# A change to a kernel

A Trainium2 kernel in Tile. Each change is traced through the code before it is run; then its result is given, and at the end why.

## The inputs

From the reference program:

~~~python
D_MODEL = 1024
BATCH = 1
SEQ = 512
DEPTH = 1
N_MEM = 256
RMS_EPS = 1e-6
GN_EPS = 1e-5
ATT_HEADS = 8
ATT_HEAD_DIM = 64
ATT_WIDTH = ATT_HEADS * ATT_HEAD_DIM
ROT_DIM = ATT_HEAD_DIM // 4
ROPE_THETA = 500000.0
DILATED_PATTERNS = ((128, 1), (512, 4), (2048, 16))
RET_HEADS = 4
RET_HEAD_DIM = 128
RET_WIDTH = RET_HEADS * RET_HEAD_DIM
RET_CHUNK = 128
RET_ROPE_THETA = 10000.0
MIX_WIDTH = ATT_WIDTH + RET_WIDTH
IN_PROJ_WIDTH = 3 * ATT_WIDTH + 4 * RET_WIDTH
XATT_HEADS = 4
XATT_HEAD_DIM = D_MODEL // XATT_HEADS
FFN_HIDDEN = -(-(8 * D_MODEL) // (3 * 256)) * 256
kernel_name = "hymba_dilated_retention_hybrid_layer"
_drawn_inputs = setup_inputs
def setup_inputs(seed: int = 0) -> dict:
    key = jax.random.key(seed)
    ks = jax.random.split(key, 20)
    def w(k, shape, fan_in):
        return jax.random.normal(k, shape, jnp.float32) * (fan_in ** -0.5)
    def gain(k, n):
        return 1.0 + 0.05 * jax.random.normal(k, (DEPTH, n), jnp.float32)
    return {
        "x": jax.random.normal(ks[0], (BATCH, SEQ, D_MODEL), jnp.float32),
        "mem": jax.random.normal(ks[1], (BATCH, N_MEM, D_MODEL), jnp.float32),
        "pre_mix_g": gain(ks[2], D_MODEL),
        "post_mix_g": gain(ks[3], D_MODEL),
        "w_in": w(ks[4], (DEPTH, D_MODEL, IN_PROJ_WIDTH), D_MODEL),
        "attn_gn_g": gain(ks[5], ATT_WIDTH),
        "ret_gn_g": gain(ks[6], RET_WIDTH),
        "w_out": w(ks[7], (DEPTH, MIX_WIDTH, D_MODEL), MIX_WIDTH),
        "pre_mem_g": gain(ks[8], D_MODEL),
        "post_mem_g": gain(ks[9], D_MODEL),
        "mem_norm_g": gain(ks[10], D_MODEL),
        "w_q_mem": w(ks[11], (DEPTH, D_MODEL, D_MODEL), D_MODEL),
        "w_kv_mem": w(ks[12], (DEPTH, D_MODEL, 2 * D_MODEL), D_MODEL),
        "w_o_mem": w(ks[13], (DEPTH, D_MODEL, D_MODEL), D_MODEL),
        "pre_ffn_g": gain(ks[14], D_MODEL),
        "post_ffn_g": gain(ks[15], D_MODEL),
        "w_gate_up": w(ks[16], (DEPTH, D_MODEL, 2 * FFN_HIDDEN), D_MODEL),
        "w_down": w(ks[17], (DEPTH, FFN_HIDDEN, D_MODEL), FFN_HIDDEN),
    }
def setup_inputs(seed=0):
    import zlib
    import numpy as np
    out = dict(_drawn_inputs(seed))
    spreads = {}
    factors = {'ret_gn_g': 2.731}
    for name, (base, spread) in spreads.items():
        noise = np.random.default_rng([zlib.crc32(name.encode()), seed]).standard_normal(out[name].shape)
        drawn = base * np.exp(spread * noise) if base else spread * noise
        out[name] = __import__('jax').numpy.asarray(drawn.astype(out[name].dtype))
    for name, factor in factors.items():
        out[name] = (out[name] * factor).astype(out[name].dtype)
    return out
~~~

## The kernel

This version passes the check below. Parts that the changes do not touch are left out, as marked.

~~~python
import math
from contextlib import ExitStack
import numpy as np
import concourse.bass as bass
import concourse.tile as tile
from concourse import mybir
from concourse.masks import make_identity
from concourse._compat import with_exitstack
F32 = mybir.dt.float32
F32R = mybir.dt.float32r
BF16 = mybir.dt.bfloat16
I32 = mybir.dt.int32
AF = mybir.ActivationFunctionType
ALU = mybir.AluOpType
AX = mybir.AxisListType
P = 128
D = 1024
S = 512
NM = 256
KT = D // P
TB = S // P
AH, AD = 8, 64
RH, RD = 4, 128
ROT = 16
XH, XD = 4, 256
FF = 2816
FT = FF // P
EPS = 1e-6
GN_EPS = 1e-5
PATTERNS = ((128, 1), (512, 4), (2048, 16))
NEG = -1.0e30
@with_exitstack
def hybrid_layer(ctx, tc, t, out):
    nc = tc.nc
    cp = ctx.enter_context(tc.tile_pool(name="cp", bufs=1))
    up = ctx.enter_context(tc.tile_pool(name="up", bufs=23))
    wk = ctx.enter_context(tc.tile_pool(name="wk", bufs=4))
    sm = ctx.enter_context(tc.tile_pool(name="sm", bufs=4))
    psp = ctx.enter_context(tc.tile_pool(name="psp", bufs=8, space=bass.MemoryType.PSUM))
    cnt = [0]
    def uname(p):
        cnt[0] += 1
        return f"{p}{cnt[0]}"
    def bank(name):
        return psp.tile([P, 512], F32, tag="ps", name=uname(name))
    def unit(name, dt=F32):
        return up.tile([P, 2048], dt, tag="u", name=uname(name))
    def pair(name):
        return unit(name + "h", F32R), unit(name + "l", F32R)
    def work(name):
        return wk.tile([P, 512], F32, tag="w2k", name=uname(name))
    def row(name):
        return wk.tile([P, D], F32, tag="w4k", name=uname(name), bufs=2)
    def junk():
        return wk.tile([P, D], BF16, tag="junk", name=uname("junk"), bufs=1)
    def small(shape, name):
        big = math.prod(shape[1:]) > 8
        return sm.tile(shape, F32, tag="big" if big else "tiny", name=uname(name), bufs=2 if big else 32)
    def cut(pr, *idx):
        return pr[0][idx], pr[1][idx]
    def part(pr, c0, n):
        return pr[0][:, c0:c0 + n], pr[1][:, c0:c0 + n]
    def mm3(o, sta, mov, start, stop):
        (sh, sl), (mh, ml) = sta, mov
        nc.tensor.matmul(o, lhsT=sh, rhs=mh, start=start, stop=False)
        nc.tensor.matmul(o, lhsT=sh, rhs=ml, start=False, stop=False)
        nc.tensor.matmul(o, lhsT=sl, rhs=mh, start=False, stop=stop)
    def split(src, hi, lo, scale=None):
        if scale is None:
            nc.scalar.copy(hi, src)
            nc.vector.tensor_sub(lo, src, hi.bitcast(F32))
        else:
            nc.scalar.mul(hi, src, scale)
            nc.vector.scalar_tensor_tensor(lo, src, scale, hi.bitcast(F32), op0=ALU.mult, op1=ALU.subtract)
    chunks = [(name, i) for name, idx in (
        ("w_in", range(14)), ("w_kv", range(8)), ("w_out", (2, 3, 0, 1)), ("w_q", range(4)), ("w_o", range(4)),
        ("w_gu", range(FT)), ("w_dn", range(FT // 2))) for i in idx]
    loaded = {}
    def load(pieces=1, swap=False):
        key = chunks.pop(0)
        src = t[key[0]][key[1]]
        raw = unit("raw")
        w = pair("w")
        n = 2048 // pieces
        for i in range(pieces):
            c = slice(i * n, (i + 1) * n)
            nc.sync.dma_start(raw[:, c], src[:, c])
        n = 2048 // max(2, pieces)
        for i in range(max(2, pieces)):
            c = slice(i * n, (i + 1) * n)
            if swap and i == 0:
                nc.vector.tensor_copy(w[0][:, c], raw[:, c])
                nc.vector.tensor_sub(w[1][:, c], raw[:, c], w[0][:, c].bitcast(F32))
            else:
                split(raw[:, c], w[0][:, c], w[1][:, c])
        loaded[key] = w
    def take(name, i, ahead=2):
        while (name, i) not in loaded:
            load()
        while chunks and len(loaded) - 1 < ahead:
            load()
        return loaded.pop((name, i))
    def ahead(name, i):
        while (name, i) in chunks:
            load()
    def rsqrt(v, n, name, e=None):
        e = e or nc.vector
        y = small([P, n], name + "y")
        w = small([P, n], name + "w")
        if n == 1:
            nv = small([P, 1], name + "n")
            e.tensor_scalar(y.bitcast(I32), v.bitcast(I32), -0.5, 1597463007.0, op0=ALU.mult, op1=ALU.add)
            e.tensor_scalar_mul(nv, v, -0.5)
            for _ in range(3):
                e.tensor_scalar(w, y, y, nv, op0=ALU.mult, op1=ALU.mult)
                e.tensor_scalar(y, w, 1.5, y, op0=ALU.add, op1=ALU.mult)
            return y
        nc.vector.tensor_scalar(y.bitcast(I32), v.bitcast(I32), -0.5, 1597463007.0, op0=ALU.mult, op1=ALU.add)
        for _ in range(3):
            nc.vector.tensor_mul(w, y, y)
            nc.vector.scalar_tensor_tensor(w, w, -0.5, v, op0=ALU.mult, op1=ALU.mult)
            nc.vector.scalar_tensor_tensor(y, w, 1.5, y, op0=ALU.add, op1=ALU.mult)
        return y
    def row_rstd(rows, n, width, name, eps=EPS, e=None):
        ss = small([P, n], name + "s")
        for i, r in enumerate(rows):
            nc.scalar.activation(junk()[:, :width], r, AF.Square, accum_out=ss[:, i:i + 1])
        v = small([P, n], name + "v")
        (e or nc.vector).tensor_scalar(v, ss, 1.0 / width, eps, op0=ALU.mult, op1=ALU.add)
        return rsqrt(v, n, name, e)
    def load_rows(name):
        x = [unit("x") for _ in range(2)]
        for i in range(2):
            nc.sync.dma_start(x[i].rearrange("p (b d) -> p b d", b=2),
                              t["x"][i * 256:(i + 1) * 256, :].rearrange("(b p) d -> p b d", p=P))
        return [x[b // 2][:, (b % 2) * D:(b % 2 + 1) * D] for b in range(TB)]
    def load_gain(name):
        g = wk.tile([P, D], F32, tag="g", name=uname("g"), bufs=2)
        src = t[name]
        nc.sync.dma_start(g, bass.AP(tensor=src.tensor, offset=src.offset, ap=[[0, P], [1, D]]))
        return g
    def bcast_row(col, n, dst):
        ps = bank("bc")
        for b in range(n):
            dg = wk.tile([P, P], F32, tag="diag", name=uname("diag"), bufs=1)
            nc.vector.tensor_scalar_mul(dg, ident, col[:, b:b + 1])
            nc.tensor.matmul(ps[:, b * P:(b + 1) * P], lhsT=ones, rhs=dg, start=True, stop=True)
        nc.vector.tensor_copy(dst, ps[:, :n * P])
    gT = cp.tile([P, 3, KT], F32, name="gT")
    nc.scalar.dma_start(gT, t["gT"])
    hT = [pair("hT") for _ in range(2)]
    def hx(k, c0, n):
        return part(hT[k // 4], (k % 4) * S + c0, n)
    def load_xT(k, between=None):
        raw = work("xraw")
        nc.sync.dma_start(raw, t["xT"][:, k, :])
        if between:
            between()
        split(raw, *hx(k, 0, S), gT[:, 0, k:k + 1])
    ident = cp.tile([P, P], F32, name="ident")
    ones = cp.tile([P, P], F32, name="ones")
    nc.gpsimd.memset(ones, 1.0)
    make_identity(nc, ident)
    nc.scalar.mul(junk()[:, :1], ones[:, :1], ones[:, :1])
    load_xT(0, lambda: load(4, True))
    load_xT(1)
    load_xT(2)
    load_xT(3)
    load(2)
    for k in range(4, KT):
        load_xT(k)
    load()
    x = load_rows("x")
    load()
    w_rqk = [take("w_in", i, 0) for i in range(4)]
    rope = unit("rope").rearrange("p (c s) -> p c s", c=4)
    nc.sync.dma_start(rope, t["rope"])
    warm = bank("warm")
    for _ in range(10):
        nc.tensor.matmul(warm[:, :P], lhsT=ones, rhs=ones, start=True, stop=True)
    rqT, rkT = unit("rqT"), unit("rkT")
    pss = [bank("rqk") for _ in range(8)]
    def rqk(f, k):
        w = w_rqk[k // 2]
        mm3(pss[f], part(w, (k % 2) * D + f * P, P), hx(k, 0, S), k == 0, k == KT - 1)
    for k in range(4):
        for f in range(8):
            rqk(f, k)
    ahead("w_in", 4)
    rstd0 = row_rstd(x, TB, D, "r0")
    rbc = None
    for f in range(8):
        for k in range(4, KT):
            rqk(f, k)
        ps = pss[f]
        if rbc is None:
            sc = work("sc")
            nc.scalar.copy(sc, ps)
            ps = sc
            pss[0] = None
            rbc = work("rbc")
            bcast_row(rstd0, TB, rbc)
            for i in range(4):
                nc.gpsimd.tensor_mul(rope[:, i, :], rope[:, i, :], rbc)
        dst = (rqT if f % 2 == 0 else rkT)[:, (f // 2) * S:(f // 2 + 1) * S]
        t1, t2 = work("t1"), work("t2")
        nc.vector.tensor_mul(t1, ps, rope[:, 0, :])
        nc.vector.tensor_mul(t2[0:64], ps[64:128], rope[64:128, 1, :])
        nc.vector.tensor_mul(t2[64:128], ps[0:64], rope[0:64, 1, :])
        nc.gpsimd.tensor_add(dst, t1, t2)
    w_rqk.clear()
    def tok_proj(c0, name, evict):
        ws = []
        def one(b):
            if b == 0:
                ws[:] = [take("w_in", c0, 1), take("w_in", c0 + 1, 2)]
            ps = bank(name)
            for k in range(KT):
                mm3(ps, hx(k, b * P, P), part(ws[k // 4], (k % 4) * 512, 512), k == 0, k == KT - 1)
            if b == TB - 1:
                ws.clear()
            evict(b, ps)
        return [lambda b=b: one(b) for b in range(TB)]
    rv, rg = unit("rv"), unit("rg")
    def evict_rv(b, ps):
        nc.scalar.mul(rv[:, b * 512:(b + 1) * 512], ps, rstd0[:, b:b + 1])
    def evict_rg(b, ps):
        nc.scalar.activation(rg[:, b * 512:(b + 1) * 512], ps, AF.Silu, scale=rstd0[:, b:b + 1])
    for f in tok_proj(4, "rv", evict_rv):
        f()
    rtab = unit("rtab")
    nc.sync.dma_start(rtab[:, :2 * 512], t["rtab"])
    decay, xi = (rtab[:, i * 512:(i + 1) * 512].rearrange("p (h s) -> p h s", h=RH) for i in range(2))
    zeta = cp.tile([P, RH], F32, name="zeta")
    nc.sync.dma_start(zeta, t["zeta"])
    lmask = cp.tile([P, S], F32, name="lmask")
    nc.sync.dma_start(lmask, t["lmask"])
# ... lines 238 to 241 left out
    def yx(k, c0, n):
        return part(yT[k // 4], (k % 4) * S + c0, n)
    def y_transposed(src, k):
        if k // 4 not in yT:
            yT[k // 4] = pair("yT")
        ps = bank("yt")
        for b in range(TB):
            c = b * 512 + (k % 4) * P
            nc.tensor.transpose(ps[:, b * P:(b + 1) * P], src[:, c:c + P], ident)
        split(ps, *yx(k, 0, S), gT[:, 2, k:k + 1])
    inn, key, state = {}, {}, {}
    def ret_inner(h):
        u = unit("ret")
        inn[h] = u
        ps, kt = bank("inn"), bank("kt")
        for c in range(TB):
            s0 = slice(h * S + c * P, h * S + (c + 1) * P)
            nc.tensor.matmul(ps[:, c * P:(c + 1) * P], lhsT=rkT[:, s0], rhs=rqT[:, s0], start=True, stop=True)
        for c in range(TB - 1):
            nc.tensor.transpose(kt[:, c * P:(c + 1) * P], rkT[:, h * S + c * P:h * S + (c + 1) * P], ident)
        nc.vector.tensor_mul(u[:, :512].rearrange("p (c s) -> p c s", c=TB), ps.rearrange("p (c s) -> p c s", c=TB),
                             decay[:, h, None, :].to_broadcast([P, TB, P]))
        nc.scalar.mul(u[:, 512:896], kt[:, :384], zeta[:, h:h + 1])
        nc.gpsimd.tensor_mul(u[:, 896:1280].rearrange("p (c s) -> p c s", c=TB - 1),
                             rqT[:, h * S + P:(h + 1) * S].rearrange("p (c s) -> p c s", c=TB - 1),
                             xi[:, h, None, :].to_broadcast([P, TB - 1, P]))
    def ret_state(h):
        u = inn[h]
        ps = bank("rs")
# ... lines 271 to 283 left out
        mv = small([P, TB, 2], "rmv")
# ... lines 285 to 307 left out
    def ret_out(h):
        y_transposed(rg, 4 + h)
# ... lines 310 to 313 left out
    def split_q(f, v):
        for i, (h, g) in enumerate(((ha, hb), (hb, ha))):
            o = qk[f][:, i * S:(i + 1) * S]
            nc.scalar.copy(o[h], v[h])
            nc.vector.tensor_sub(o[g], v[h], o[h].bitcast(F32))
    def split_k(f, v):
        for i, (h, g) in enumerate(((ha, hb), (hb, ha))):
            o = qk[f][:, (2 + i) * S:(3 + i) * S]
            l = kl[f // 2][:, (f % 2) * 2 * S + i * S:(f % 2) * 2 * S + (i + 1) * S]
            nc.scalar.copy(o[h], v[h])
            nc.vector.tensor_sub(l[h], v[h], o[h].bitcast(F32))
            nc.scalar.copy(o[g], o[h].bitcast(F32))
            nc.gpsimd.tensor_copy(l[g], l[h].bitcast(F32))
    hr = ROT // 2
    swap = [*range(hr, ROT), *range(hr), *range(ROT, 32)]
    late = []
    def flush():
        while late:
            fn, f, v = late.pop()
            fn(f, v)
    def head_proj(c0, store, name):
        ws = {}
        def one(f):
            if f % 2 == 0:
                ws[0] = take("w_in", c0 + f // 2)
            w = ws[0]
            ps = bank(name)
            for k in range(KT):
                mm3(ps, part(w, k * 256 + (f % 2) * P, P), hx(k, 0, S), k == 0, k == KT - 1)
            t1, t2 = work("t1"), work("t2")
            nc.vector.tensor_mul(t1, ps, rope[:, 2, :])
            nc.vector.stream_shuffle(t2, ps, swap)
            e = nc.vector if f == 3 else nc.gpsimd
            e.tensor_mul(t2, t2, rope[:, 3, :])
            e.tensor_add(t1, t1, t2)
            flush()
            late.append((store, f, t1))
        return [lambda f=f: one(f) for f in range(4)]
    def av_block(b, h0=0, n=AH):
        c = (b % 2) * 1024 + h0 * P
        return av[b // 2][:, c:c + n * P]
    def evict_av(b, ps):
        o = av_block(b).rearrange("p (h t d) -> p h t d", h=AH, t=2)
        v = ps.rearrange("p (h d) -> p h d", h=AH)
        nc.scalar.mul(o[:, :, 0, :], v, rstd0[:, b:b + 1])
        nc.vector.scalar_tensor_tensor(o[:, :, 1, :], v, rstd0[:, b:b + 1], o[:, :, 0, :].bitcast(F32),
                                       op0=ALU.mult, op1=ALU.subtract)
# ... lines 361 to 396 left out
        hi, lo = pair("pT")
# ... lines 398 to 404 left out
        for i, (c0, n) in enumerate(((0, 512), (512, 384), (1024, 384))):
            split(bk[i][:, :n], hi[:, c0:c0 + n], lo[:, c0:c0 + n])
        pTs[h] = hi, lo
    def att_values(h):
        pr, hh = h // 2, h % 2
        rows = slice(hh * 64, hh * 64 + 64)
        ps = bank("oT")
        u = pTs.pop(h)
        for kb, (c0, n, q0) in enumerate(pcol):
            for i in range(2):
                nc.tensor.matmul(ps[:, q0:q0 + n], lhsT=av_block(kb, h, 1), rhs=u[i][:, c0:c0 + n],
                                 start=kb == 0 and i == 0, stop=kb == TB - 1 and i == 1)
        if hh == 0:
            oTb[pr] = work("ot")
        ol = work("ol")
        nc.scalar.copy(ol[ha], ps[hb])
        nc.vector.tensor_add(oTb[pr][rows], ps[ha], ol[ha])
    def att_norm(pr):
        ot = oTb.pop(pr)
        l = lsum.pop(pr)
        ps = bank("otr")
        for b in range(TB):
            nc.tensor.transpose(ps[:, b * P:(b + 1) * P], ot[:, b * P:(b + 1) * P], ident)
        sq = work("sq")
        nc.scalar.activation(sq, ps, AF.Square)
        ss = small([P, TB, 2], "ass")
        nc.vector.tensor_reduce(ss, sq.rearrange("p (b h d) -> p b h d", b=TB, h=2), axis=AX.X, op=ALU.add)
        l2 = small([P, TB, 2], "al2")
        nc.vector.tensor_mul(l2, l, l)
        nc.vector.tensor_scalar_mul(l2, l2, EPS)
        v = small([P, TB * 2], "avv")
        nc.vector.scalar_tensor_tensor(v.rearrange("p (b h) -> p b h", b=TB), ss, 1.0 / AD, l2,
                                       op0=ALU.mult, op1=ALU.add)
        rs = rsqrt(v, TB * 2, "ar").rearrange("p (b h) -> p b h", b=TB)
        y = ya.rearrange("p (b q h d) -> p b q h d", b=TB, q=4, h=2)[:, :, pr]
        nc.vector.tensor_tensor(y,
                                ps.rearrange("p (b h d) -> p b h d", b=TB, h=2),
                                rs[:, :, :, None].to_broadcast([P, TB, 2, AD]), op=ALU.mult)
    def att_out(pr):
        y_transposed(ya, pr)
    mem = {}
    def mem_prepare():
        raw = unit("memTr").rearrange("p (k s) -> p k s", k=KT)
        nc.sync.dma_start(raw, t["memT"])
        m = pair("memT")
        for k in range(KT):
            split(raw[:, k, :], *part(m, k * NM, NM), gT[:, 1, k:k + 1])
        mem["T"] = m
        mem["k"], mem["v"] = pair("kT"), pair("vm")
    def mem_stats():
        mrow = unit("mrow").rearrange("p (b d) -> p b d", b=2)
        nc.sync.dma_start(mrow, t["mem"].rearrange("(b p) d -> p b d", p=P))
        mem["r"] = row_rstd([mrow[:, b, :] for b in range(2)], 2, D, "rm")
        mem["bc"] = cp.tile([P, NM], F32, name="mbc")
        bcast_row(mem["r"], 2, mem["bc"])
    def mem_keys(f):
        if f % 2 == 0:
            mem["w"] = take("w_kv", f // 2, 1)
        ps = bank("mk")
        for k in range(KT):
            mm3(ps[:, :NM], part(mem["w"], k * 256 + (f % 2) * P, P), part(mem["T"], k * NM, NM), k == 0, k == KT - 1)
        kf = work("kf")
        nc.vector.tensor_mul(kf[:, :NM], ps[:, :NM], mem["bc"])
        hi, lo = part(mem["k"], f * NM, NM)
        nc.scalar.copy(hi, kf[:, :NM])
        nc.gpsimd.tensor_sub(lo, kf[:, :NM], hi.bitcast(F32))
    def mem_values(c, b):
        if b == 0:
            mem["w"] = [take("w_kv", 4 + 2 * c + i, i) for i in range(2)]
        ps = bank("mv")
        for k in range(KT):
            mm3(ps, part(mem["T"], k * NM + b * P, P), part(mem["w"][k // 4], (k % 4) * 512, 512), k == 0, k == KT - 1)
        vf = work("vf")
        nc.scalar.mul(vf, ps, mem["r"][:, b:b + 1])
        hi, lo = part(mem["v"], b * D + c * 512, 512)
        nc.scalar.copy(hi, vf)
        nc.gpsimd.tensor_sub(lo, vf, hi.bitcast(F32))
    aq = head_proj(8, split_q, "aq")
    ak = head_proj(10, split_k, "ak")
    ret_inner(0)
# ... lines 485 to 489 left out
    rest = aq + ak
    for step in ((ret_outer, 0), None, (ret_state, 1), (ret_inner, 2), None, (ret_outer, 1), (ret_state, 2), None,
                 (ret_inner, 3), (ret_outer, 2), None, (ret_state, 3), None, (ret_outer, 3)):
        if step:
            step[0](step[1])
        else:
            rest.pop(0)()
    avs = tok_proj(12, "av", evict_av)
# ... lines 498 to 508 left out
    def filler(n=1):
        for _ in range(n):
            if fill:
                fill.pop(0)()
    for i in range(AH):
        if i != 1:
            att_transposes(i)
        if i:
            filler()
        if i % 2 == 0 and i >= 2:
            att_norm(i // 2 - 1)
        if i + 2 < AH:
# ... lines 521 to 524 left out
            filler()
        att_values(i)
    x = load_rows("x")
    g1 = load_gain("post_mix_g")
    ret_out(0)
    att_norm(3)
    ret_out(1)
    filler()
    ret_out(2)
    ret_out(3)
    for p in range(3):
        att_out(p)
    ahead("w_out", 2)
    filler(9)
    att_out(3)
    w_out = {c: take("w_out", c, 0) for c in (2, 3, 0, 1)}
    def residual(pss, b, g, e=None, cuts=((0, 512), (512, 512))):
        e = e or nc.vector
        ss = small([P, len(cuts)], "ps")
        z = row("z")
        v = small([P, 1], "pv")
        for i, (c0, n) in enumerate(cuts):
            c = slice(c0, c0 + n)
            ps = pss[c0 // 512][:, c0 % 512:c0 % 512 + n]
            nc.scalar.activation(junk()[:, :n], ps, AF.Square, accum_out=ss[:, i:i + 1])
            e.tensor_scalar(v, ss[:, i:i + 1], 1.0 / D, v if i else EPS, op0=ALU.mult, op1=ALU.add)
            nc.vector.tensor_mul(z[:, c], ps, g[:, c])
        rs = rsqrt(v, 1, "pr", e)
        for c0, n in cuts:
            c = slice(c0, c0 + n)
            nc.vector.scalar_tensor_tensor(x[b][:, c], z[:, c], rs, x[b][:, c], op0=ALU.mult, op1=ALU.add)
    def normed(b, g, e=None):
        rs = row_rstd([x[b]], 1, D, "nr", e=e)
        h = row("h")
        nc.vector.scalar_tensor_tensor(h, x[b], rs, g, op0=ALU.mult, op1=ALU.mult)
        return h
    def transposed(src, dst, nt, c0):
        for half in range(2):
            ps = bank("tp")
            for j in range(4):
                k = half * 4 + j
                nc.tensor.transpose(ps[:, j * P:(j + 1) * P], src[:, k * P:(k + 1) * P], ident)
            d = [a.rearrange("p (k s) -> p k s", s=nt)[:, half * 4:half * 4 + 4, c0:c0 + P] for a in dst(half)]
            split(ps.rearrange("p (k s) -> p k s", k=4), *d)
    order = (4, 5, 6, 7, 0, 1, 2, 3)
    def out_proj(bs, lhs, ws, ks, name, outer, mid=None):
        pss = {b: [bank(name) for _ in range(2)] for b in bs}
        def one(b, n, i):
            k = ks[i]
            mm3(pss[b][n], lhs(k, b), part(ws[k // 2], (k % 2) * D + n * 512, 512), i == 0, i == KT - 1)
        for c in range(outer):
            for b in bs:
                for n in range(2):
                    for i in (2 * c, 2 * c + 1):
                        one(b, n, i)
        for b in bs:
            for n in range(2):
                if mid and (b, n) == (bs[-1], 1 if len(bs) == 1 else 0):
                    mid()
                for i in range(2 * outer, KT):
                    one(b, n, i)
        return pss
    def y_lhs(k, b):
        return yx(k, b * P, P)
    g2 = load_gain("pre_mem_g")
    HT = 2
    h2 = {}
    def mix_half(hf, mid=None):
        bs = (2 * hf, 2 * hf + 1)
        pss = out_proj(bs, y_lhs, w_out, order, "o1", 2, mid)
        hs = []
        for b in bs:
            e = nc.gpsimd if b == 3 else nc.vector
            residual(pss[b], b, g1, e)
            hs.append(normed(b, g2, e))
        return hs
    def to_half(hs, hf, store):
        p = pair("hh")
        for i, h in enumerate(hs):
            transposed(h, lambda half: p, 256, i * P)
        store[hf] = p
    hs0 = mix_half(0)
    hs1 = mix_half(1, lambda: to_half(hs0, 0, h2))
    w_out.clear()
    wq = [take("w_q", c, 0) for c in range(4)]
    qT, pT, oT = {}, {}, {}
    def query(hf, f):
        if f == 0:
            qT[hf] = pair("qT")
        ps = bank("q")
        for k in range(KT):
            mm3(ps[:, :256], part(wq[f // 2], k * 256 + (f % 2) * P, P), part(h2[hf], k * 256, 256), k == 0, k == KT - 1)
        split(ps[:, :256], *part(qT[hf], f * 256, 256))
    xs = XD ** -0.5
    pms = {}
    def x_scores(b):
        hf, c0 = b // 2, (b % 2) * P
        pm = row("pm")
        l = small([P, XH], "xl")
        mx = small([P, XH], "xm")
        nm = small([P, XH], "xn")
        rl = small([P, XH], "xr")
        kT = mem["k"]
        for hp in range(2):
            ps = bank("xs")
            for h in (2 * hp, 2 * hp + 1):
                for d in range(2):
                    f = 2 * h + d
                    mm3(ps[:, (h % 2) * NM:(h % 2 + 1) * NM], part(qT[hf], f * 256 + c0, P), part(kT, f * NM, NM),
                        d == 0, d == 1)
            c = slice(2 * hp, 2 * hp + 2)
            nc.vector.tensor_reduce(mx[:, c], ps.rearrange("p (h m) -> p h m", h=2), axis=AX.X, op=ALU.max)
            nc.vector.tensor_scalar_mul(nm[:, c], mx[:, c], -xs)
            for h in (2 * hp, 2 * hp + 1):
                nc.scalar.activation(pm[:, h * NM:(h + 1) * NM], ps[:, (h % 2) * NM:(h % 2 + 1) * NM], AF.Exp,
                                     bias=nm[:, h:h + 1], scale=xs, accum_out=l[:, h:h + 1])
            nc.vector.reciprocal(rl[:, c], l[:, c])
            for h in (2 * hp, 2 * hp + 1):
                m = slice(h * NM, (h + 1) * NM)
                nc.vector.tensor_scalar_mul(pm[:, m], pm[:, m], rl[:, h:h + 1])
        pms[b] = pm
    def x_transposes(b):
        hf = b // 2
        if b % 2 == 0:
            pT[hf] = pair("xpT")
        transposed(pms.pop(b), lambda half: pT[hf], 256, (b % 2) * P)
    def x_values(hf):
        oT[hf] = pair("oTx")
        v = mem["v"]
        for f in range(8):
            h = f // 2
            ps = bank("xo")
            for m in range(2):
                mm3(ps[:, :256], part(v, m * D + f * P, P), part(pT[hf], (2 * h + m) * 256, 256), m == 0, m == 1)
            split(ps[:, :256], *part(oT[hf], f * 256, 256))
        del pT[hf]
    def o_lhs(k, b):
        return part(oT[b // 2], k * 256 + (b % 2) * P, P)
    for f in range(8):
        query(0, f)
# ... lines 665 to 671 left out
    query(1, 6)
    query(1, 7)
    h2.clear()
    wo = [take("w_o", c, 0) for c in range(4)]
    g3 = load_gain("post_mem_g")
    x_transposes(0)
    x_scores(2)
    x_transposes(1)
    x_scores(3)
    x_values(0)
    x_transposes(2)
    nat = tuple(range(KT))
    g4 = load_gain("pre_ffn_g")
    h3 = [pair("h3") for _ in range(2)]
    def mem_block(b, mid=None):
        residual(out_proj((b,), o_lhs, wo, nat, "o2", 0, mid)[b], b, g3, nc.gpsimd)
        return normed(b, g4, nc.gpsimd)
    def h3_block(h, b):
        transposed(h, lambda half: [a.rearrange("p (k s) -> p k s", k=4) for a in h3[half]], S, b * P)
    def to_h3(h, b):
        for half in range(2):
            ps = bank("tp")
            for j in range(4):
                k = half * 4 + j
                nc.tensor.transpose(ps[:, j * P:(j + 1) * P], h[:, k * P:(k + 1) * P], ident)
            d = [a.rearrange("p (k s) -> p k s", k=4)[:, :, b * P:(b + 1) * P] for a in h3[half]]
            split(ps.rearrange("p (k s) -> p k s", k=4), *d)
    h = mem_block(0, lambda: x_transposes(3))
    x_values(1)
    ha = mem_block(1)
# ... lines 702 to 706 left out
    def gx(k, c0, n):
        return part(h3[k // 4], (k % 4) * S + c0, n)
    def gate_up(w, pg, pu, c0, n):
        for j, ps in enumerate((pg, pu)):
            for k in range(KT):
                mm3(ps[:, c0:c0 + n], part(w, k * 256 + j * P, P), gx(k, c0, n), k == 0, k == KT - 1)
    def swish(f, pg, pu):
        sg = work("sg")
        nc.scalar.activation(sg, pg, AF.Silu)
        if f % 4 == 0:
            af.append(unit("af"))
        nc.vector.tensor_mul(af[-1][:, (f % 4) * S:(f % 4 + 1) * S], sg, pu)
    first = []
    for f in range(2):
        w, pg, pu = take("w_gu", f), bank("g"), bank("u")
        gate_up(w, pg, pu, 0, 256)
        if f == 0:
            to_h3(hb, 2)
        first.append((w, pg, pu))
    to_h3(hc, 3)
    for f, (w, pg, pu) in enumerate(first):
        gate_up(w, pg, pu, 256, 256)
        swish(f, pg, pu)
    first.clear()
    for f in range(2, FT):
        w, pg, pu = take("w_gu", f), bank("g"), bank("u")
        gate_up(w, pg, pu, 0, S)
        swish(f, pg, pu)
    g5 = load_gain("post_ffn_g")
    aT = {}
    def split_a(i):
        hi, lo = pair("a")
        for j in range(min(4, FT - 4 * i)):
            c = slice(j * S, (j + 1) * S)
            nc.scalar.copy(hi[:, c], af[i][:, c])
            nc.gpsimd.tensor_sub(lo[:, c], af[i][:, c], hi[:, c].bitcast(F32))
        aT[i] = hi, lo
    pss = [[bank("dn") for _ in range(2)] for _ in range(TB)]
    NL = 4
    halves = ((0, 512), (512, 512))
    cuts = [halves] * TB
    def down(b, c0, n, k, w):
        mm3(pss[b][c0 // 512][:, c0 % 512:c0 % 512 + n], part(aT[k // 4], (k % 4) * S + b * P, P),
            part(w, (k % 2) * D + c0, n), k == 0, k == FT - 1)
    for c in range(FT // 2 - NL):
        if c % 2 == 0:
            split_a(c // 2)
        w = take("w_dn", c)
        for b in range(TB):
            for c0, n in cuts[b]:
                for k in (2 * c, 2 * c + 1):
                    down(b, c0, n, k, w)
    for i in range(len(af)):
        if i not in aT:
            split_a(i)
    ws = [take("w_dn", c, 0) for c in range(FT // 2 - NL, FT // 2)]
    for b in range(TB):
        for c0, n in cuts[b]:
            for k in range(FT - 2 * NL, FT):
                down(b, c0, n, k, ws[k // 2 - (FT // 2 - NL)])
        residual(pss[b], b, g5, cuts=cuts[b])
        for i, (c0, n) in enumerate(cuts[b]):
            (nc.sync, nc.scalar)[i % 2].dma_start(out[b * P:(b + 1) * P, c0:c0 + n], x[b][:, c0:c0 + n])
def _constants():
    f = np.float32
    pos = np.arange(S).astype(f)
    def table(dim, theta):
        inv = (f(theta) ** (-(np.arange(0, dim, 2).astype(f) / f(dim)))).astype(f)
        ang = pos[:, None] * inv[None, :]
        return np.cos(ang).astype(f), np.sin(ang).astype(f)
    rope = np.zeros((P, 4, S), f)
    cos, sin = table(RD, 10000.0)
    rope[:64, 0], rope[64:, 0] = cos.T, cos.T
    rope[:64, 1], rope[64:, 1] = sin.T, -sin.T
    cos, sin = table(ROT, 500000.0)
    rope[:, 2] = 1.0
    for r in (0, 64):
        rope[r:r + 8, 2], rope[r + 8:r + 16, 2] = cos.T, cos.T
        rope[r:r + 8, 3], rope[r + 8:r + 16, 3] = -sin.T, sin.T
    log_g = np.log(f(1.0) - f(2.0) ** (f(-5.0) - np.arange(RH, dtype=f))).astype(f)
    n = np.arange(P, dtype=f)
    rel = n[None, None, :] - n[:, None, None]
    decay = np.where(rel >= 0, np.exp(log_g[None, :, None] * np.maximum(rel, 0)), 0) * RD ** -0.5
    xi = np.broadcast_to(np.exp(log_g[:, None] * (n + 1)), (P, RH, P))
    rtab = np.concatenate([decay.reshape(P, -1), xi.reshape(P, -1)], axis=1)
    zeta = np.exp(log_g[None, :] * (P - 1 - n[:, None])) * RD ** -0.5
    d = np.arange(P)[:, None] + (S - P) - np.arange(S)[None, :]
    cnt = sum(((d >= 0) & (d <= w) & (d % r == 0)).astype(np.int64) for w, r in PATTERNS)
    lmask = np.where(cnt > 0, np.log(np.maximum(cnt, 1)) / AD ** -0.5, NEG)
    return {"rope": rope, "rtab": np.ascontiguousarray(rtab, f), "zeta": np.ascontiguousarray(zeta, f), "lmask": np.ascontiguousarray(lmask, f)}
def _layout(inp):
    a = {k: np.asarray(v) for k, v in inp.items()}
    def cols(w, c0):
        return w[:, c0:c0 + 256].reshape(KT, P, 256).transpose(1, 0, 2).reshape(P, 2048)
    def tiles(w, ca, cb):
        return np.concatenate([w[:, ca:ca + P].reshape(KT, P, P), w[:, cb:cb + P].reshape(KT, P, P)], axis=2) \
            .transpose(1, 0, 2).reshape(P, 2048)
    def wide(w, c0, half):
        return w[half * 512:(half + 1) * 512, c0:c0 + 512].reshape(4, P, 512).transpose(1, 0, 2).reshape(P, 2048)
    def rows(w):
        n = w.shape[0] // 256
        return w.reshape(n, 2, P, w.shape[1]).transpose(0, 2, 1, 3).reshape(n, P, 2048)
    wi = a["w_in"][0]
    rqk = np.concatenate([wi[:, c0 + h * P:c0 + (h + 1) * P] for h in range(RH) for c0 in (1536, 2048)], axis=1)
    w_in = list(rows(rqk))
    for c0 in (2560, 3072):
        w_in += [wide(wi, c0, 0), wide(wi, c0, 1)]
    for c0 in (0, 512):
# ... lines 815 to 817 left out
    w_kv = [cols(kv, 256 * c) for c in range(4)]
    for c0 in (1024, 1536):
# ... lines 820 to 823 left out
    mem = a["mem"][0]
    gT = np.stack([a["pre_mix_g"][0], a["mem_norm_g"][0],
                   np.concatenate([a["attn_gn_g"][0], a["ret_gn_g"][0]])])
    return {
# ... lines 828 to 832 left out
        "w_gu": np.stack(w_gu), "w_dn": rows(a["w_down"][0]),
        "post_mix_g": a["post_mix_g"], "pre_mem_g": a["pre_mem_g"], "post_mem_g": a["post_mem_g"],
        "pre_ffn_g": a["pre_ffn_g"], "post_ffn_g": a["post_ffn_g"],
    }
def kernel(**inputs):
    import concourse.bacc as _bacc
    import concourse.tile as _tile
    from concourse.bass_utils import run_bass_kernel_spmd as _run
    nc = _bacc.Bacc("TRN2", target_bir_lowering=False, num_devices=1, dynamic_dma_scratch_size=1024)
    arrays, aps = {}, {}
    for name, v in {**_layout(inputs), **_constants()}.items():
        v = np.ascontiguousarray(v)
        arrays[f"in_{name}"] = v
        aps[name] = nc.dram_tensor(f"in_{name}", v.shape, mybir.dt.from_np(v.dtype), kind="ExternalInput").ap()
    out = nc.dram_tensor("out_0", (S, D), F32, kind="ExternalOutput").ap()
    with _tile.TileContext(nc) as tc:
        hybrid_layer(tc, aps, out)
    r = _run(nc, [arrays], core_ids=[0])
    return r.results[0]["out_0"].reshape(1, S, D)
~~~

## The check

Each version is built for the chip and then run in the instruction-level simulator with its race detector on. The run must end, and the outputs must be finite and agree with the reference within bounds. A version can fail by a data race, a semaphore race, a deadlock, NaN or inf, wrong values, a read of memory that it has not written, or a refusal by the build. The simulator fills memory that was never written with NaN and refuses most reads of bytes that still belong to an earlier tile. Tile gives a tile its slot at its first write; tiles of one tag take their slots in the order in which the code first writes them, while other ready work may be reordered; a deadlock over slots is found when the kernel is built.

## Change 1, to the kernel above

~~~diff
--- before.py
+++ after.py
@@ -34,6 +34,7 @@
     nc = tc.nc
     cp = ctx.enter_context(tc.tile_pool(name="cp", bufs=1))
     up = ctx.enter_context(tc.tile_pool(name="up", bufs=23))
+    rawp = ctx.enter_context(tc.tile_pool(name="rawp", bufs=2))
     wk = ctx.enter_context(tc.tile_pool(name="wk", bufs=4))
     sm = ctx.enter_context(tc.tile_pool(name="sm", bufs=4))
     psp = ctx.enter_context(tc.tile_pool(name="psp", bufs=8, space=bass.MemoryType.PSUM))
@@ -50,7 +51,7 @@
     def work(name):
         return wk.tile([P, 512], F32, tag="w2k", name=uname(name))
     def row(name):
-        return wk.tile([P, D], F32, tag="w4k", name=uname(name), bufs=2)
+        return unit(name)[:, :D]
     def junk():
         return wk.tile([P, D], BF16, tag="junk", name=uname("junk"), bufs=1)
     def small(shape, name):
@@ -75,34 +76,47 @@
     chunks = [(name, i) for name, idx in (
         ("w_in", range(14)), ("w_kv", range(8)), ("w_out", (2, 3, 0, 1)), ("w_q", range(4)), ("w_o", range(4)),
         ("w_gu", range(FT)), ("w_dn", range(FT // 2))) for i in idx]
-    loaded = {}
-    def load(pieces=1, swap=False):
+    fetched, ready, taken = [], {}, set()
+    LOW = {"w_kv": "p", "w_out": "p"}
+    def fetch(pieces=1):
+        if not chunks:
+            return
         key = chunks.pop(0)
         src = t[key[0]][key[1]]
-        raw = unit("raw")
-        w = pair("w")
+        raw = rawp.tile([P, 2048], F32, tag="raw", name=uname("raw"))
         n = 2048 // pieces
         for i in range(pieces):
-            c = slice(i * n, (i + 1) * n)
-            nc.sync.dma_start(raw[:, c], src[:, c])
-        n = 2048 // max(2, pieces)
-        for i in range(max(2, pieces)):
-            c = slice(i * n, (i + 1) * n)
-            if swap and i == 0:
-                nc.vector.tensor_copy(w[0][:, c], raw[:, c])
-                nc.vector.tensor_sub(w[1][:, c], raw[:, c], w[0][:, c].bitcast(F32))
-            else:
-                split(raw[:, c], w[0][:, c], w[1][:, c])
-        loaded[key] = w
-    def take(name, i, ahead=2):
-        while (name, i) not in loaded:
-            load()
-        while chunks and len(loaded) - 1 < ahead:
-            load()
-        return loaded.pop((name, i))
-    def ahead(name, i):
-        while (name, i) in chunks:
-            load()
+            nc.sync.dma_start(raw[:, i * n:(i + 1) * n], src[:, i * n:(i + 1) * n])
+        fetched.append([key, raw, None, 0])
+    def piece(n=1024, first=False):
+        if not fetched:
+            return False
+        e = fetched[0]
+        if e[2] is None:
+            e[2] = pair("w")
+        key, raw, w, c0 = e
+        c = slice(c0, c0 + n)
+        if first:
+            nc.vector.tensor_copy(w[0][:, c], raw[:, c])
+        else:
+            nc.scalar.copy(w[0][:, c], raw[:, c])
+        low = nc.gpsimd if LOW.get(key[0]) == "p" else nc.vector
+        low.tensor_sub(w[1][:, c], raw[:, c], w[0][:, c].bitcast(F32))
+        e[3] += n
+        ready[key] = w
+        if e[3] == 2048:
+            fetched.pop(0)
+            fetch()
+        return True
+    def bg(n=1, ahead=2):
+        for _ in range(n):
+            if fetched and (len(ready) - (fetched[0][0] in ready) < ahead):
+                piece()
+    def take(name, i):
+        key = (name, i)
+        while key not in ready or (fetched and fetched[0][0] == key):
+            assert piece()
+        return ready.pop(key)
     def rsqrt(v, n, name, e=None):
         e = e or nc.vector
         y = small([P, n], name + "y")
@@ -134,11 +148,14 @@
             nc.sync.dma_start(x[i].rearrange("p (b d) -> p b d", b=2),
                               t["x"][i * 256:(i + 1) * 256, :].rearrange("(b p) d -> p b d", p=P))
         return [x[b // 2][:, (b % 2) * D:(b % 2 + 1) * D] for b in range(TB)]
-    def load_gain(name):
-        g = wk.tile([P, D], F32, tag="g", name=uname("g"), bufs=2)
-        src = t[name]
-        nc.sync.dma_start(g, bass.AP(tensor=src.tensor, offset=src.offset, ap=[[0, P], [1, D]]))
-        return g
+    def load_gains(*names):
+        u = unit("g")
+        out = []
+        for i, name in enumerate(names):
+            src = t[name]
+            out.append(u[:, i * D:(i + 1) * D])
+            nc.sync.dma_start(out[-1], bass.AP(tensor=src.tensor, offset=src.offset, ap=[[0, P], [1, D]]))
+        return out
     def bcast_row(col, n, dst):
         ps = bank("bc")
         for b in range(n):
@@ -151,47 +168,62 @@
     hT = [pair("hT") for _ in range(2)]
     def hx(k, c0, n):
         return part(hT[k // 4], (k % 4) * S + c0, n)
-    def load_xT(k, between=None):
-        raw = work("xraw")
-        nc.sync.dma_start(raw, t["xT"][:, k, :])
-        if between:
-            between()
-        split(raw, *hx(k, 0, S), gT[:, 0, k:k + 1])
+    xraw = {}
+    def fetch_xT(k):
+        xraw[k] = work("xraw")
+        nc.sync.dma_start(xraw[k], t["xT"][:, k, :])
+    def split_xT(k):
+        split(xraw.pop(k), *hx(k, 0, S), gT[:, 0, k:k + 1])
     ident = cp.tile([P, P], F32, name="ident")
     ones = cp.tile([P, P], F32, name="ones")
     nc.gpsimd.memset(ones, 1.0)
     make_identity(nc, ident)
     nc.scalar.mul(junk()[:, :1], ones[:, :1], ones[:, :1])
-    load_xT(0, lambda: load(4, True))
-    load_xT(1)
-    load_xT(2)
-    load_xT(3)
-    load(2)
-    for k in range(4, KT):
-        load_xT(k)
-    load()
-    x = load_rows("x")
-    load()
-    w_rqk = [take("w_in", i, 0) for i in range(4)]
+    fetch_xT(0)
+    fetch(4)
+    for k in (1, 2, 3):
+        fetch_xT(k)
+    split_xT(0)
+    fetch(2)
+    fetch_xT(4)
+    piece(512, True)
+    piece(512)
+    split_xT(1)
+    piece(512)
+    piece(512)
+    split_xT(2)
+    split_xT(3)
     rope = unit("rope").rearrange("p (c s) -> p c s", c=4)
-    nc.sync.dma_start(rope, t["rope"])
     warm = bank("warm")
     for _ in range(10):
         nc.tensor.matmul(warm[:, :P], lhsT=ones, rhs=ones, start=True, stop=True)
     rqT, rkT = unit("rqT"), unit("rkT")
     pss = [bank("rqk") for _ in range(8)]
+    w_rqk = {}
     def rqk(f, k):
-        w = w_rqk[k // 2]
-        mm3(pss[f], part(w, (k % 2) * D + f * P, P), hx(k, 0, S), k == 0, k == KT - 1)
+        mm3(pss[f], part(w_rqk[k // 2], (k % 2) * D + f * P, P), hx(k, 0, S), k == 0, k == KT - 1)
     for k in range(4):
+        if k % 2 == 0:
+            w_rqk[k // 2] = take("w_in", k // 2)
         for f in range(8):
             rqk(f, k)
-    ahead("w_in", 4)
+            if f in (1, 6):
+                bg(1)
+            elif f == 3:
+                split_xT(k + 4)
+                if k + 5 < KT:
+                    fetch_xT(k + 5)
+        if k == 1:
+            x = load_rows("x")
+            nc.sync.dma_start(rope, t["rope"])
+    w_rqk[2], w_rqk[3] = take("w_in", 2), take("w_in", 3)
     rstd0 = row_rstd(x, TB, D, "r0")
     rbc = None
     for f in range(8):
         for k in range(4, KT):
             rqk(f, k)
+        if f % 2 == 1:
+            bg(1)
         ps = pss[f]
         if rbc is None:
             sc = work("sc")
@@ -204,21 +236,23 @@
                 nc.gpsimd.tensor_mul(rope[:, i, :], rope[:, i, :], rbc)
         dst = (rqT if f % 2 == 0 else rkT)[:, (f // 2) * S:(f // 2 + 1) * S]
         t1, t2 = work("t1"), work("t2")
+        nc.scalar.copy(t2[0:64], ps[64:128])
+        nc.scalar.copy(t2[64:128], ps[0:64])
         nc.vector.tensor_mul(t1, ps, rope[:, 0, :])
-        nc.vector.tensor_mul(t2[0:64], ps[64:128], rope[64:128, 1, :])
-        nc.vector.tensor_mul(t2[64:128], ps[0:64], rope[0:64, 1, :])
+        nc.vector.tensor_mul(t2, t2, rope[:, 1, :])
         nc.gpsimd.tensor_add(dst, t1, t2)
     w_rqk.clear()
     def tok_proj(c0, name, evict):
         ws = []
         def one(b):
             if b == 0:
-                ws[:] = [take("w_in", c0, 1), take("w_in", c0 + 1, 2)]
+                ws[:] = [take("w_in", c0), take("w_in", c0 + 1)]
             ps = bank(name)
             for k in range(KT):
                 mm3(ps, hx(k, b * P, P), part(ws[k // 4], (k % 4) * 512, 512), k == 0, k == KT - 1)
             if b == TB - 1:
                 ws.clear()
+            bg(1)
             evict(b, ps)
         return [lambda b=b: one(b) for b in range(TB)]
     rv, rg = unit("rv"), unit("rg")
@@ -340,6 +374,7 @@
             ps = bank(name)
             for k in range(KT):
                 mm3(ps, part(w, k * 256 + (f % 2) * P, P), hx(k, 0, S), k == 0, k == KT - 1)
+            bg(1)
             t1, t2 = work("t1"), work("t2")
             nc.vector.tensor_mul(t1, ps, rope[:, 2, :])
             nc.vector.stream_shuffle(t2, ps, swap)
@@ -459,26 +494,32 @@
         bcast_row(mem["r"], 2, mem["bc"])
     def mem_keys(f):
         if f % 2 == 0:
-            mem["w"] = take("w_kv", f // 2, 1)
+            mem["w"] = take("w_kv", f // 2)
         ps = bank("mk")
         for k in range(KT):
             mm3(ps[:, :NM], part(mem["w"], k * 256 + (f % 2) * P, P), part(mem["T"], k * NM, NM), k == 0, k == KT - 1)
+        bg(1)
         kf = work("kf")
         nc.vector.tensor_mul(kf[:, :NM], ps[:, :NM], mem["bc"])
         hi, lo = part(mem["k"], f * NM, NM)
         nc.scalar.copy(hi, kf[:, :NM])
         nc.gpsimd.tensor_sub(lo, kf[:, :NM], hi.bitcast(F32))
-    def mem_values(c, b):
-        if b == 0:
-            mem["w"] = [take("w_kv", 4 + 2 * c + i, i) for i in range(2)]
-        ps = bank("mv")
-        for k in range(KT):
-            mm3(ps, part(mem["T"], k * NM + b * P, P), part(mem["w"][k // 4], (k % 4) * 512, 512), k == 0, k == KT - 1)
-        vf = work("vf")
-        nc.scalar.mul(vf, ps, mem["r"][:, b:b + 1])
-        hi, lo = part(mem["v"], b * D + c * 512, 512)
-        nc.scalar.copy(hi, vf)
-        nc.gpsimd.tensor_sub(lo, vf, hi.bitcast(F32))
+    mvb = {}
+    def mem_values(c, half):
+        w = take("w_kv", 4 + 2 * c + half)
+        for b in range(2):
+            if half == 0:
+                mvb[b] = bank("mv")
+            for k in range(4):
+                kk = half * 4 + k
+                mm3(mvb[b], part(mem["T"], kk * NM + b * P, P), part(w, k * 512, 512), kk == 0, kk == KT - 1)
+            bg(1)
+            if half:
+                vf = work("vf")
+                nc.scalar.mul(vf, mvb[b], mem["r"][:, b:b + 1])
+                hi, lo = part(mem["v"], b * D + c * 512, 512)
+                nc.scalar.copy(hi, vf)
+                nc.gpsimd.tensor_sub(lo, vf, hi.bitcast(F32))
     aq = head_proj(8, split_q, "aq")
     ak = head_proj(10, split_k, "ak")
     ret_inner(0)
@@ -525,7 +566,7 @@
             filler()
         att_values(i)
     x = load_rows("x")
-    g1 = load_gain("post_mix_g")
+    g1, g2 = load_gains("post_mix_g", "pre_mem_g")
     ret_out(0)
     att_norm(3)
     ret_out(1)
@@ -534,10 +575,9 @@
     ret_out(3)
     for p in range(3):
         att_out(p)
-    ahead("w_out", 2)
     filler(9)
     att_out(3)
-    w_out = {c: take("w_out", c, 0) for c in (2, 3, 0, 1)}
+    w_out = {c: take("w_out", c) for c in (2, 3, 0, 1)}
     def residual(pss, b, g, e=None, cuts=((0, 512), (512, 512))):
         e = e or nc.vector
         ss = small([P, len(cuts)], "ps")
@@ -583,10 +623,10 @@
                     mid()
                 for i in range(2 * outer, KT):
                     one(b, n, i)
+                bg(1, 4)
         return pss
     def y_lhs(k, b):
         return yx(k, b * P, P)
-    g2 = load_gain("pre_mem_g")
     HT = 2
     h2 = {}
     def mix_half(hf, mid=None):
@@ -606,7 +646,7 @@
     hs0 = mix_half(0)
     hs1 = mix_half(1, lambda: to_half(hs0, 0, h2))
     w_out.clear()
-    wq = [take("w_q", c, 0) for c in range(4)]
+    wq = [take("w_q", c) for c in range(4)]
     qT, pT, oT = {}, {}, {}
     def query(hf, f):
         if f == 0:
@@ -614,6 +654,8 @@
         ps = bank("q")
         for k in range(KT):
             mm3(ps[:, :256], part(wq[f // 2], k * 256 + (f % 2) * P, P), part(h2[hf], k * 256, 256), k == 0, k == KT - 1)
+        if hf and f > 1:
+            bg(1, 4)
         split(ps[:, :256], *part(qT[hf], f * 256, 256))
     xs = XD ** -0.5
     pms = {}
@@ -672,8 +714,8 @@
     query(1, 6)
     query(1, 7)
     h2.clear()
-    wo = [take("w_o", c, 0) for c in range(4)]
-    g3 = load_gain("post_mem_g")
+    wo = [take("w_o", c) for c in range(4)]
+    g3, g4 = load_gains("post_mem_g", "pre_ffn_g")
     x_transposes(0)
     x_scores(2)
     x_transposes(1)
@@ -681,7 +723,6 @@
     x_values(0)
     x_transposes(2)
     nat = tuple(range(KT))
-    g4 = load_gain("pre_ffn_g")
     h3 = [pair("h3") for _ in range(2)]
     def mem_block(b, mid=None):
         residual(out_proj((b,), o_lhs, wo, nat, "o2", 0, mid)[b], b, g3, nc.gpsimd)
@@ -710,6 +751,7 @@
         for j, ps in enumerate((pg, pu)):
             for k in range(KT):
                 mm3(ps[:, c0:c0 + n], part(w, k * 256 + j * P, P), gx(k, c0, n), k == 0, k == KT - 1)
+            bg(1)
     def swish(f, pg, pu):
         sg = work("sg")
         nc.scalar.activation(sg, pg, AF.Silu)
@@ -732,7 +774,7 @@
         w, pg, pu = take("w_gu", f), bank("g"), bank("u")
         gate_up(w, pg, pu, 0, S)
         swish(f, pg, pu)
-    g5 = load_gain("post_ffn_g")
+    g5, = load_gains("post_ffn_g")
     aT = {}
     def split_a(i):
         hi, lo = pair("a")
@@ -756,10 +798,12 @@
             for c0, n in cuts[b]:
                 for k in (2 * c, 2 * c + 1):
                     down(b, c0, n, k, w)
+            if b % 2:
+                bg(1, NL)
     for i in range(len(af)):
         if i not in aT:
             split_a(i)
-    ws = [take("w_dn", c, 0) for c in range(FT // 2 - NL, FT // 2)]
+    ws = [take("w_dn", c) for c in range(FT // 2 - NL, FT // 2)]
     for b in range(TB):
         for c0, n in cuts[b]:
             for k in range(FT - 2 * NL, FT):
@@ -777,7 +821,7 @@
     rope = np.zeros((P, 4, S), f)
     cos, sin = table(RD, 10000.0)
     rope[:64, 0], rope[64:, 0] = cos.T, cos.T
-    rope[:64, 1], rope[64:, 1] = sin.T, -sin.T
+    rope[:64, 1], rope[64:, 1] = -sin.T, sin.T
     cos, sin = table(ROT, 500000.0)
     rope[:, 2] = 1.0
     for r in (0, 64):
@@ -845,7 +889,7 @@
         arrays[f"in_{name}"] = v
         aps[name] = nc.dram_tensor(f"in_{name}", v.shape, mybir.dt.from_np(v.dtype), kind="ExternalInput").ap()
     out = nc.dram_tensor("out_0", (S, D), F32, kind="ExternalOutput").ap()
-    with _tile.TileContext(nc) as tc:
+    with _tile.TileContext(nc, linearize=True) as tc:
         hybrid_layer(tc, aps, out)
     r = _run(nc, [arrays], core_ids=[0])
     return r.results[0]["out_0"].reshape(1, S, D)
~~~

### Trace

1. Hunks in order.
 - New pool `rawp`, 2 slots of [P, 2048] F32.
 - `row` moves from tag `w4k` to tag `u`.
 - `load`/`take`/`ahead` become `fetch`/`piece`/`bg`/`take`; raws move to `rawp`, and weight pairs stay in `u`.
 - `load_gains` puts two gains in one `u` unit and drops tag `g`.
 - xT loading splits into `fetch_xT`/`split_xT` (tag `w2k`, 4 slots).
 - The prologue is reordered; `rope` is loaded after k == 1.
 - Retention rotary: two ScalarE copies across halves, one full multiply, signs of `rope[:, 1]` swapped.
 - `bg` calls appear in projections, `mem_keys`, `mem_values`, `out_proj`, `query`, `gate_up` and the down loop.
 - `mem_values(c, half)` keeps two banks open across calls.
 - `TileContext(nc, linearize=True)`.

2. Space. Added: `rawp` 2 × 8192 = 16384 bytes per partition. Removed: `w4k` 2 × 4096 and `g` 2 × 4096 = 16384. The net change is 0, and `up` stays at 23 slots of 8192. No new pressure on total SBUF comes from this.

3. Names. `load_gain`, `load`, `ahead` and `loaded` lose every printed use; g1 to g5 all come from `load_gains`, with `g5, =` unpacking a list of one. Each `take` shown has two arguments. `mvb` is made before `mem_values`.

4. `fetch`/`piece`, first trips. `fetch(4)` and `fetch(2)` fill both `rawp` slots with w_in 0 and 1. Four `piece` calls of 512 bring `e[3]` to 2048, then `fetched.pop(0)` and `fetch()` issue w_in 2. Does that third raw lack a slot? All readers of the first raw precede it in the code, so its release depends only on earlier instructions. Python names still holding it cannot matter: `warm` and eight `rqk` banks are also all named at once in an 8-bank pool, so release must follow accessors. Settled.

5. Half-filled weights. Could a matmul read a pair with only its first half written? `take` loops `while key not in ready or (fetched and fetched[0][0] == key)`, so a partial front chunk is completed before it is returned. The order of takes (w_in, w_kv 4+2c+half, w_out 2,3,0,1, then w_q) matches `chunks` if the unseen filler list visits halves in order.

6. Prologue. xraw 0 to 3 take four `w2k` slots; `split_xT(0)` precedes `fetch_xT(4)`. In the k loop, k=0 splits 4 and fetches 5, k=1 splits 5 and fetches 6, k=3 splits 7 and fetches nothing. The second half of the projection reads hx(4..7) only after that. At k=0 `bg` completes w_in 1 (f=1 and f=6), k=1 completes 2, k=2 completes 3; at k=3 two are ready, so nothing is loaded. `rope` is written by its DMA before the GpSimd multiply by `rbc`. Every read here has its writer.

7. Rotary. Old: `t2[0:64] = ps[64:128] * rope[64:128, 1]`, with that table -sin. New: the copy gives t2[0:64] = ps[64:128], multiplied by rope[0:64, 1], now -sin. The upper half gives ps[0:64] * sin in both. Scaling by `rbc` is the same on every partition, and the two inputs of each multiply start at one partition. Values are equal; ScalarE may read PSUM by the Trainium skill's PSUM page.

8. `mem_values`. Each b has its own bank, `kk == 0` starts and `kk == KT - 1` stops across the two calls, so no second group clears a bank in between. The eviction happens at half 1 and covers c*512 columns for both b. The left-out lines of att_scores and att_transposes hide their full bank counts, so no claim is made there.

9. Units of tag `u` while attention runs. `mem_keys` now can hold one taken and two ready chunks, 6 units, where the old code asked for one ahead. The other holders in this phase lie partly in left-out lines, so the sum cannot be formed. The question goes to a phase that is fully printed.

10. Units at `mix_half(0)`. What is live, meaning written already and read again later in program order?
 - `x = load_rows("x")`: 2, used to the end.
 - `load_gains("post_mix_g", "pre_mem_g")`: 1; g1 and g2 both serve all four blocks.
 - yT[0] and yT[1], two pairs: 4, read again by `mix_half(1)`.
 - mem["k"] and mem["v"]: 4, read by `x_scores` and `x_values`.
 - w_out chunks 2, 3, 0, 1: four pairs, 8, all read by `mix_half(1)` too.
 The sum is 19. `rg`, `ya` and memT have had their last visible reads.

11. Then `out_proj` runs with bs = (0, 1), calling `bg(1, 4)` after each of the groups (0,0), (0,1), (1,0), (1,1). After the four w_out takes, `ready` is empty and `fetched` holds w_q 0 and 1. Test per trip: 0 < 4 gives w_q 0, first half, and allocates its pair (21 units); the next completes it; the third has 1 < 4 and allocates w_q 1 (23 units); the fourth completes it, since `len(ready)` is 2 less 1. All 23 slots are now held.

12. Next is `residual(pss[0], 0, g1)`: `z = row("z")` is now `unit(name)[:, :D]`, first written by `nc.vector.tensor_mul(z[:, c], ps, g[:, c])`. This is a 24th unit. Does anything free a slot before it? w_out and yT are last read by the matmuls of `mix_half(1)`, w_q by `query`, the mem pairs by x_scores and x_values, g1 and g2 by block 3, x by the final store. All of these lie after this instruction in the code. `normed` then wants h, and `hs` holds two of these, so the shortage is more than one.

13. Could other ready work get past it? The matmuls of `mix_half(1)` need only four more banks, of eight, and do not read z, so a reordering scheduler might complete them and free w_out. But `linearize=True` asks for the traced order, in which z's write comes before those matmuls and also before the transposes in `mid`. Taken so, the write waits for a release that itself waits for instructions behind it: a cycle over slots, found at the build.

14. Remaining places. In the old code `z` and `h` had their own `w4k` slots and w_q loads came only after `w_out.clear()`, so this phase asked for 18 units of `u` there. The tail uses `bg(1, NL)` and four last chunks of w_dn; it is not reached.

15. Weighing. Arithmetic, signs, names and the raw ring hold up. The fault is the count of 19 + 4 held units against 23 slots when `z` is first written, with the traced order imposed. It comes from printed lines alone; the only doubt is how strictly `linearize` keeps the order. The forecast is a deadlock over slots of tag `u`, reported when the kernel is built.

Verdict before the run: it deadlocks (chance of passing: 9 in 100).

### Result

The version deadlocked.

~~~text
DeadlockException: Deadlock detected!
Tile z442_2698 (needed by I-2703, InstTensorTensor from kernel.py::591) is waiting for a slot of tag 'u' of pool 'up' (bufs=23); all of that tag's slots are held by g390_2361, kTh231_1549, kTl232_1550, vmh233_1551, vml234_1552, wh415_2497, wh419_2530, wh425_2565, wh428_2573, wh435_2645, wh438_2677, wl416_2498, wl420_2531, wl426_2566, wl429_2574, wl436_2646, wl439_2678, x388_2357, x389_2358, yTh391_2364, yTh409_2461, yTl392_2365, yTl410_2462.
If the tiles on a line above must be live at the same time, raise bufs= for their tag or give some of them another tag.
  line 892, in kernel: with _tile.TileContext(nc, linearize=True) as tc:
~~~

## Trying a fix

Steps 10 to 12 found it: `z442` is the 24th unit; the listed holders are x 2, g 1, yT 4, mem 4, w pairs 12. Prefetching must wait until `mid` frees `hs0`. The memory blocks likely have the same slip, so they stop at two chunks.

~~~diff
--- before.py
+++ after.py
@@ -624,5 +624,6 @@
                 for i in range(2 * outer, KT):
                     one(b, n, i)
-                bg(1, 4)
+                if b == 3 or not outer:
+                    bg(1, 2)
         return pss
     def y_lhs(k, b):
~~~

In `mix_half(0)` the 19 units plus `h` and `z` make 21. At `mid`, two `h` rows and the `hh` pair make exactly 23; the rows then go, and one w_q pair again makes 23. The memory blocks have at most two w_gu pairs, likely 23 when h3 is first written, though left-out lines decide that order. Queries and the tail count lower. The zero margin and the hidden lines are the main risk. Chance of passing: 77 in 100.

The patched version passed the check.

The pass bears out the cause, and the patch cures the fault for the check; the patched version was not run on a chip. "exactly 23" is false: the outer loop of `mix_half(1)` first ends `w_out` 2, 3 and `yT[1]`, 6 units, giving 17 both times. So "must wait until `mid`" is false too: by count one w_q pair fits in half 0, an overlap given up. The limit for memory blocks guesses at left-out lines and was not tested alone.

## Why change 1 failed

The deciding rule, shown by message and code, is that, in an imposed order, a write waiting for a slot cannot precede the reads that release it. Before the change, `row` had its own tag `w4k`, and the `w_q` takes came after `w_out.clear()`, so in the code neither `z` and `h` nor `w_q` pairs asked for units of `u` before the last reads of `w_out`.

On a chip. The build stops while the instructions are being ordered, so no program exists and nothing reaches a chip.

The trace in hindsight. Steps 10 to 13 decided it and hold. Step 15 left open how strictly `linearize` keeps the order; the deadlock came at that write, as forecast. Step 10 inferred from the visible reads that `rg`, `ya` and memT were dead, and the holder list confirms it. Step 5's filler order and step 9's attention-phase sum rested on left-out lines; the failing build got past that phase without a slot deadlock, and the patched version passed with it unchanged.

To carry over. When a change moves temporaries into a shared tag or prefetches further ahead into one, count at each first write of that tag the new tile and the tiles already written and still to be read later, including the prefetched pairs, against bufs. In a linearized program, take the traced order as imposed; otherwise other ready work may free a slot first.
